# A change to a kernel

A Trainium2 kernel in Tile. Each change is traced through the code before it is run; then its result is given, and at the end why.

## The inputs

From the reference program:

~~~python
D_MODEL = 1024
BATCH = 1
SEQ = 512
DEPTH = 2
GRID_W = 64
CTX_LEN = 256
SSD_HEADS = 16
SSD_HEAD_DIM = 64
SSD_INNER = SSD_HEADS * SSD_HEAD_DIM
SSD_GROUPS = 2
SSD_STATE = 128
SSD_CONV = 5
SSD_CHUNK = 128
SSD_XBC = SSD_INNER + 2 * SSD_GROUPS * SSD_STATE
HG_HEADS = 8
HG_DK = 128
HG_DV = D_MODEL // HG_HEADS
HG_INNER_K = HG_HEADS * HG_DK
HG_INNER_V = HG_HEADS * HG_DV
HG_CHUNK = 64
IN_SIZES = (SSD_INNER, SSD_XBC, 2 * SSD_HEADS, HG_INNER_K, 2 * HG_INNER_K, HG_INNER_V, HG_INNER_V)
IN_TOTAL = sum(IN_SIZES)
MIX_OUT = SSD_INNER + HG_INNER_V
CONF_KERNEL = 31
D_FF = 2816
FFN_CONV = 3
N_EVEN = (DEPTH + 1) // 2
N_ODD = DEPTH // 2
ALPHA = (2 * DEPTH) ** 0.25
BETA = (8 * DEPTH) ** -0.25
EPS = 1e-5
F32 = jnp.float32
_first_inputs = first_inputs
_narrow_inputs = first_inputs
DEPTH_2 = 1
HEAD_DIM = 64
NSA_HEADS = 6
NSA_KV_HEADS = 2
NSA_GROUP = NSA_HEADS // NSA_KV_HEADS
RWKV_HEADS = 4
MOBA_HEADS = 6
D_NSA = NSA_HEADS * HEAD_DIM
CMP_LEN = 32
BIG = 1e9
def setup_inputs(seed=0):
    out = dict(first_inputs(seed))
    for name, value in second_inputs(seed + 1).items():
        if name != "x":
            out[name + "_2"] = value
    return out
def setup_inputs(seed=0):
    import zlib
    import numpy as np
    out = dict(_drawn_inputs(seed))
    spreads = {}
    factors = {'ssd_d': 8.0, 'nsa_cmp_pos_2': 2.858}
    for name, (base, spread) in spreads.items():
        noise = np.random.default_rng([zlib.crc32(name.encode()), seed]).standard_normal(out[name].shape)
        drawn = base * np.exp(spread * noise) if base else spread * noise
        out[name] = jnp.asarray(drawn.astype(out[name].dtype))
    for name, factor in factors.items():
        out[name] = (out[name] * factor).astype(out[name].dtype)
    return out
~~~

## The kernel

This version passes the check below. Parts that the changes do not touch are left out, as marked.

~~~python
import math
from contextlib import ExitStack, nullcontext
import itertools
import numpy as np
import concourse.bass as bass
import concourse.tile as tile
from concourse import mybir
F32 = mybir.dt.float32
F32R = mybir.dt.float32r
I32 = mybir.dt.int32
AF = mybir.ActivationFunctionType
OP = mybir.AluOpType
AX = mybir.AxisListType
P = 128
T = 512
TC = 256
# ... lines 17 to 35 left out
class Pack:
    def __init__(self):
        self.parts, self.at, self.n = [], {}, 0
    def add(self, name, a):
        self.at[name] = (self.n, a.shape[1])
        self.parts.append(a)
        self.n += a.shape[1]
def lay_out(i):
# ... lines 44 to 73 left out
    for nm, src in (("rmu", "mu"), ("rw0", "w0"), ("ra0", "a0"), ("rkk", "k_k"), ("rka", "k_a"), ("rrk", "r_k"),
                    ("rlw", "lnx_w"), ("rlb", "lnx_b")):
        pk.add(nm, _cols(g("rw_" + src)))
# ... lines 77 to 117 left out
    neg = np.float32(-1e30)
# ... lines 119 to 128 left out
class Norm:
# ... lines 130 to 135 left out
    def weights(self, pool, g, b):
# ... lines 137 to 148 left out
        nc.tensor.matmul(ps, K.cm("ones"), r, start=True, stop=True)
# ... lines 150 to 153 left out
    def tile(self, n, s, piv=(), free=False):
        K, nc = self.K, self.nc
        self.s.append(s)
        if self.mean:
            if n == 0:
                self.sh = sh = self.pool.tile([P, T], F32R, name="sh") if self.pool else K.t("sh", F32R)
                nc.scalar.copy(sh, s)
                pp = K.x("pp")
                nc.tensor.matmul(pp, K.mean128, sh, start=True, stop=True)
                self.piv = K.t("pv")
                nc.scalar.copy(self.piv, pp)
                for t in piv:
                    nc.gpsimd.tensor_sub(t, t, self.piv)
            if not free:
                nc.vector.tensor_sub(s, s, self.piv)
        q = K.t("q")
        nc.scalar.activation(q, s, AF.Square)
        G = nc.gpsimd
        if self.mean:
            self.plain(0, s, n)
        self.plain(3, q, n)
        if self.gb:
            self.weighed(1, s, n, 1)
            self.weighed(2, s, n, 2)
            self.weighed(4, q, n, 1)
# ... lines 179 to 206 left out
    def half(self, n, s, h):
        K, nc = self.K, self.nc
        mm = nc.tensor.matmul
        if h == 0 and len(self.s) < KD:
            self.s.append(s)
# ... lines 212 to 215 left out
        if n == self.n0:
            self.st[h] = K.x("st", (P, 2, 5))
            for i, j in enumerate(sorted(self.sums)):
# ... lines 219 to 231 left out
    def stats(self, h):
# ... lines 233 to 237 left out
        if not self.mean:
            nc.scalar.activation(ms, st[:, :, 3], AF.Sqrt, bias=K.epsc[:, self.eps:self.eps + 1], scale=1.0 / D)
# ... lines 240 to 243 left out
        V.scalar_tensor_tensor(ms, st[:, :, 3], 1.0 / D, ms, op0=OP.mult, op1=OP.subtract)
        nc.scalar.activation(ms, ms, AF.Sqrt, bias=K.epsc[:, self.eps:self.eps + 1])
# ... lines 246 to 248 left out
        if self.gb:
# ... lines 250 to 258 left out
            nc.scalar.activation(rs, v2, AF.Sqrt, bias=self.c[:, 2:3], scale=1.0 / D)
# ... lines 260 to 262 left out
    def spread(self, vs):
        K = self.K
        R = K.x("R", (P, len(vs), 256))
        for i, v in enumerate(vs):
            for c in range(2):
                self.nc.tensor.matmul(R[:, i, c * P:(c + 1) * P], v[:, c:c + 1].to_broadcast([P, P]), K.ident,
                                      start=True, stop=True)
        return [R[:, i] for i in range(len(vs))]
class Kern:
    def __init__(self, tc, ins, out, at, es, dbg=None):
# ... lines 273 to 283 left out
        self.psa = pool("psa", 1, bass.MemoryType.PSUM)
        self.aux = pool("aux", 3, bass.MemoryType.PSUM)
        self.consts()
    def pool(self, name, bufs, space=None, es=None, **kw):
        kw = dict(kw)
        if space is not None:
            kw["space"] = space
        return (es or self.es).enter_context(self.tc.tile_pool(name=name, bufs=bufs, **kw))
# ... lines 292 to 294 left out
    def consts(self):
# ... lines 296 to 299 left out
        self.ident = cst.tile([P, P], F32, name="ident")
        nc.gpsimd.memset(self.ident, 1.0)
        nc.gpsimd.affine_select(self.ident, self.ident, pattern=[[1, P]], base=0, channel_multiplier=-1,
# ... lines 303 to 315 left out
        self.identr = cst.tile([P, P], F32R, name="identr")
        nc.vector.tensor_copy(self.identr, self.ident)
# ... lines 318 to 321 left out
    def cm(self, name):
        j = ("le", "lt", "ge", "gt", "ones", "head", "su", "ui").index(name)
        return self.cmt[j // 4 * 4][:, j % 4]
# ... lines 325 to 348 left out
        mm = self.nc.tensor.matmul
        mm(acc, wl, xh, start=first, stop=False)
        mm(acc, wh, xh, start=False, stop=False)
        mm(acc, wh, xl, start=False, stop=last)
    def dense(self, w, n, kt, xh, xl, group=1, hook=None):
        accs = [self.acc() for _ in range(group)]
        for k0 in range(0, kt, 8):
            k1 = min(kt, k0 + 8)
            ws = []
            for g in range(group):
                ws.append(self.ready.pop() if self.ready else
# ... lines 360 to 376 left out
    def t(self, name, dt=F32):
        return self.tmp.tile([P, T], dt, name=name, tag="t", bufs=8)
# ... lines 379 to 388 left out
    def head_load(self, ws):
        r = []
        for i, w in enumerate(ws):
            self.soon = i in self.SOON_H
            r.append((self.acc(), *self.wload(w.rearrange("p k c -> p (k c)"), KD * P)))
        self.soon = 0
        return r
    def ahead(self, w):
        self.soon = self.SOON
        self.ready.append(self.wload(w.rearrange("p k c -> p (k c)"), KD * P))
# ... lines 399 to 406 left out
    def tail(self, norm, w, kt, xh, xl, resid, fin, nt, nxt=(), hook=None):
        ws, rs = {}, []
        for h, hs in enumerate(self.halves()):
# ... lines 410 to 427 left out
            rs.append(norm.stats(h))
# ... lines 429 to 434 left out
        for h, hs in enumerate(self.halves()):
# ... lines 436 to 439 left out
    def post_ln(self, norm, ab, g, b):
        nc = self.nc
        o = {}
        def fin(h, hs, rs, ns=range(KD)):
# ... lines 444 to 449 left out
            for n in ns:
# ... lines 451 to 454 left out
                nc.scalar.activation(t, s, AF.Identity, bias=B[:, n:n + 1], scale=A[:, n:n + 1])
# ... lines 456 to 460 left out
    def post_ln_rms(self, norm, g, b, gname):
        nc = self.nc
        o = {}
        def fin(h, hs, rs, ns=range(KD)):
# ... lines 465 to 468 left out
            for n in ns:
# ... lines 470 to 472 left out
                nc.scalar.activation(s, s, AF.Identity, bias=b[:, n:n + 1], scale=g[:, n:n + 1])
# ... lines 474 to 514 left out
    def ada_head(self, q):
        nc = self.nc
        pr = self.x("pr")
        for k in range(0, KD, 2):
# ... lines 519 to 521 left out
            for j in range(2):
                r = raw[:, j * 512:(j + 1) * 512]
                nc.tensor.matmul(pr[:2], self.sv[:, k + j], r, start=k + j == 0, stop=k + j == KD - 1)
# ... lines 525 to 529 left out
        row = self.t("adarow")
        nc.vector.tensor_copy(row[:2], pr[:2])
        for j in range(4):
            nc.tensor.transpose(pt[:, j], row[:2, j * P:(j + 1) * P], self.ident[:2, :2])
# ... lines 534 to 559 left out
    def ada_steps(self, gens):
        for q, f in enumerate(gens):
# ... lines 562 to 569 left out
    def fuse_mod(self, name, g, b, scale, shift):
        nc = self.nc
        ab = self.cst.tile([P, 16], F32, name=name)
        nc.vector.tensor_mul(ab[:, 0:8], g, scale)
        nc.vector.tensor_mul(ab[:, 8:16], b, scale)
        nc.vector.tensor_add(ab[:, 8:16], ab[:, 8:16], shift)
        return ab[:, 0:8], ab[:, 8:16]
    def modulated_inputs(self, first):
# ... lines 578 to 583 left out
        def load(half):
            for k in range(4 * half, 4 * half + 4):
# ... lines 586 to 592 left out
                for src, r in zip(("x", "ctx"), land[k]):
                    nc.sync.dma_start(r, self.i[src][:, k])
        def modulate(half):
            for k in range(4 * half, 4 * half + 4):
                for a, h, l in ((0, xh, xl), (1, ch, cl)):
                    r = land[k][a]
                    sc, sh = [self.hm[2 * b + half][:, a, k % 4:k % 4 + 1] for b in (1, 0)]
                    if a == 0:
                        nc.scalar.activation(r, r, AF.Identity, scale=sc, bias=sh)
# ... lines 602 to 642 left out
    def x(self, name="x", shape=(P, T)):
        return self.aux.tile(list(shape), F32, name=name, tag="x")
# ... lines 645 to 649 left out
                return e.value
    def par(self, a, every, b):
        done = used = 0
        for c in b:
            done += c
            while used * every < done and next(a, 0) is None:
                used += 1
    def ssd_dt(self, products):
# ... lines 658 to 667 stand in the diff
        self.wy = sp.tile([P, 4, M], F32, name="wy")
        self.dec = sp.tile([P, 4, M], F32, name="dec")
        a, c = self.drain(products)
        bias = self.col("dt_bias")[:M]
        xp = self.xbcp
        v = xp.tile([P, N], F32, name="dtv", tag="xbc", bufs=4)[:M]
        nc.vector.tensor_scalar(v[:, :T], a[:M], bias, None, op0=OP.add)
        nc.vector.tensor_scalar(v[:, T:], c[:M, :TC], bias, None, op0=OP.add)
        e = xp.tile([P, N], F32, name="dte", tag="xbc", bufs=4)[:M]
        u = xp.tile([P, N], F32, name="dtu", tag="xbc", bufs=4)[:M]
        nc.scalar.activation(e, v, AF.Abs)
        nc.scalar.activation(e, e, AF.Exp, scale=-1.0)
        nc.vector.tensor_scalar(u, e, 1.0, None, op0=OP.add)
        w = xp.tile([P, N], F32, name="dtw", tag="xbc", bufs=4)[:M]
        nc.vector.tensor_scalar(w, u, -1.0, None, op0=OP.add)
        nc.vector.tensor_sub(e, e, w)
        nc.scalar.activation(u, u, AF.Ln)
        nc.vector.tensor_add(u, u, e)
        nc.vector.scalar_tensor_tensor(v, v, 0.0, u, op0=OP.max, op1=OP.add)
        ea = sp.tile([M, 1], F32, name="ea")
        nc.scalar.activation(ea, self.col("a_log")[:M], AF.Exp)
# ... lines 689 to 702 stand in the diff
            for q in range(6):
                nc.tensor.transpose(pt[:, q], src[:, q * P:(q + 1) * P], self.ident[:M, :M])
            nc.vector.tensor_copy(dst, pt)
        pt = self.x("ptp", (P, 4, M))
        for q in range(4):
# ... lines 708 to 718 stand in the diff
        ones = self.cm("ones")
        for q in range(6):
            mm(pw[:, q, F], self.cm("gt"), at[:, q, F], start=True, stop=q != 4)
            if q == 4:
                mm(pw[:, q, F], ones, at[:, 5, F], start=False, stop=True)
            mm(pw[:, q, B], self.cm("lt"), at[:, q, B], start=True, stop=q != 5)
            if q == 5:
                mm(pw[:, q, B], ones, at[:, 4, B], start=False, stop=True)
        for q in range(4):
            mm(pw[:, 6 + q, F], self.cm("le"), at[:, q, F], start=True, stop=True)
            mm(pw[:, 6 + q, B], self.cm("ge"), at[:, q, B], start=True, stop=True)
        pd = self.x("pd", (P, 4, M))
        for q in range(4):
            mm(pd[:, q], ones, at[:, q], start=True, stop=True)
        for s in (F, B):
            nc.scalar.activation(self.ws[:, :, s], pw[:, 0:6, s], AF.Exp)
            nc.scalar.activation(self.wy[:, :, s], pw[:, 6:10, s], AF.Exp)
            nc.scalar.activation(self.dec[:, :, s], pd[:, :, s], AF.Exp)
            nc.vector.tensor_mul(self.ws[:, :, s], self.ws[:, :, s], self.dtt[:, :, s])
    def conv1(self, j, lat, ctx):
        nc = self.nc
        o = self.xbcp.tile([P, T + TC], F32, name="xbc", tag="xbc", bufs=4)
        for ps, o0, n in ((lat, 0, T), (ctx, T, TC)):
# ... lines 742 to 744 left out
            nc.scalar.activation(a, ps[:, :n], AF.Identity, bias=self.col("scb", j), scale=self.col("scw", 2 * 12 + j))
# ... lines 746 to 751 left out
    def ssd_inputs(self, g, sp):
# ... lines 753 to 756 left out
        bt = sp.tile([P, 6, P], F32, name="bt")
        for q0, n in ((0, 4), (4, 2)):
            pt = self.x("ptb")
            for q in range(n):
                nc.tensor.transpose(pt[:, q * P:(q + 1) * P], bT[:, (q0 + q) * P:(q0 + q + 1) * P], self.ident)
            nc.scalar.copy(bt[:, q0:q0 + n].rearrange("p a b -> p (a b)"), pt[:, :n * P])
        ct = sp.tile([P, T], F32, name="ct")
        nc.gpsimd.tensor_copy(ct, cT[:, :T])
        pc = self.x("pcb")
# ... lines 766 to 773 stand in the diff
            for q0, n in ((0, 4), (4, 2)):
                pt = self.x("ptx")
                for q in range(n):
                    nc.tensor.transpose(pt[:, q * P:(q + 1) * P], xT[:, (q0 + q) * P:(q0 + q + 1) * P], self.ident)
                nc.scalar.copy(xs[:, q0:q0 + n, j * P:(j + 1) * P], pt.rearrange("p (q c) -> p q c", c=P)[:, :n])
# ... lines 779 to 785 stand in the diff
        h3 = lambda v: v.rearrange("p (h c) -> p h c", c=64)
        y = self.y[g] = sp.tile([P, 4, 512], F32, name="y", bufs=1)
        for q in range(4):
            nc.gpsimd.tensor_mul(h3(y[:, q]), h3(xs[:, q]),
                                 self.dsk[:, 8 * g:8 * g + 8].unsqueeze(2).to_broadcast([P, 8, 64]))
        Ss = [sp.tile([P, 512], F32, name=f"S{d}", bufs=1) for d in range(2)]
        for d in range(2):
            pS = self.x("pS")
            for a, q in enumerate((4, 5)):
# ... lines 795 to 807 left out
                xw = self.t("xw")
                nc.vector.tensor_mul(h3(xw), h3(xs[:, q]), self.heads(self.ws, q, d, g))
                pS = self.x("pS")
                mm(pS, bt[:, q], xw, start=True, stop=True)
                nc.gpsimd.tensor_mul(h3(S), h3(S), self.heads(self.dec, q, d, g))
                nc.vector.tensor_add(S, S, pS)
        def part(h, w):
            py = self.x("py", (P, 4, 64))
            for q in range(4):
# ... lines 817 to 837 stand in the diff
                    part(*late)
                yield
            w = ws[0]
            nc.vector.tensor_add(w, w, ws[1])
            if not self.PYL:
                part(h, w)
            yield
            late = h, w
        if self.PYL:
            part(*late)
            yield
    def ssd_z(self, g, tile):
# ... lines 850 to 863 left out
        for q in range(4):
            z = tile()
            nc.scalar.activation(z, acc[q], AF.Silu)
            zs.append(z)
    def ssd_out(self, g):
        nc, sp = self.nc, self.ssdp
        y = self.y[g]
        ss = sp.tile([P, 4], F32, name="ss", bufs=2)
# ... lines 872 to 875 left out
        self.rsqrt(sp, ss, ss, 1.0 / 512, LN_EPS)
        for q in range(4):
            nc.vector.tensor_scalar(y[:, q], y[:, q], ss[:, q:q + 1], None, op0=OP.mult)
        for j in range(4):
            pt = self.x("pty")
            for q in range(4):
                nc.tensor.transpose(pt[:, q * P:(q + 1) * P], y[:, q, j * P:(j + 1) * P], self.ident)
            o = self.yc_tile()
            nc.scalar.activation(o, pt, AF.Identity, scale=self.col("ssd_nw", 4 * g + j))
# ... lines 885 to 892 left out
    def alt(self, t, first):
        def at(m, o=0, n=T):
            step = (T if first == 0 else -T) + m
            return bass.AP(tensor=t.tensor, offset=t.offset + first * T + o,
# ... lines 897 to 918 left out
    def hg_in(self, h):
# ... lines 920 to 922 left out
        for d in range(2):
            a, c = yield from self.dense2(i["wf"], 8 * d + h)
            nc.scalar.activation(f[:, d], a, AF.Sigmoid)
            nc.scalar.activation(kk[:, d], a, AF.Sigmoid, scale=-1.0)
            nc.scalar.activation(fc[:, d], c[:, :TC], AF.Sigmoid)
            nc.scalar.activation(kc[:, d], c[:, :TC], AF.Sigmoid, scale=-1.0)
# ... lines 929 to 934 left out
    def hg_head(self, h):
        nc, gp = self.nc, self.glap
        mm = nc.tensor.matmul
# ... lines 938 to 940 left out
        for d in range(2):
            sp = gp.tile([P, TC], F32, name="sp", bufs=1)
            rev = lambda a, o: bass.AP(tensor=a.tensor, offset=a.offset + o, ap=[a.ap[0], [-1, TC - 1]])
            if d == 0:
                nc.vector.memset(sp[:, TC - 1:], 1.0)
                nc.vector.tensor_tensor_scan(rev(sp, TC - 2), rev(fc[:, 0], TC - 1), self.zero.to_broadcast([P, TC - 1]), 1.0,
                                             op0=OP.mult, op1=OP.add)
            else:
                nc.vector.memset(sp[:, 0:1], 1.0)
                nc.vector.tensor_tensor_scan(sp[:, 1:], fc[:, 1, :TC - 1], self.zero.to_broadcast([P, TC - 1]), 1.0, op0=OP.mult,
                                             op1=OP.add)
            nc.gpsimd.tensor_mul(kc[:, d], kc[:, d], sp)
        pt = self.x("ptk")
        kt = gp.tile([P, 4, P], F32, name="kt", bufs=1)
        for d in range(2):
            for a in range(2):
                nc.tensor.transpose(pt[:, (2 * d + a) * P:(2 * d + a + 1) * P], kc[:, d, a * P:(a + 1) * P], self.ident)
# ... lines 958 to 970 left out
        pa = self.x("pa")
        for c in range(4):
            s = slice(c * P, (c + 1) * P)
            mm(pa[:, s], kcur[:, s], q[:, s], start=True, stop=True)
        nc.vector.tensor_mul(A, pa.rearrange("p (c t) -> p c t", t=P),
                             self.ident.unsqueeze(1).to_broadcast([P, 4, P]))
# ... lines 977 to 989 left out
        while m <= 64:
            pa = self.x("pa")
            for c in range(4):
                s = slice(c * P, (c + 1) * P)
                mm(pa[:, s], kcur[:, s], self.alt(qq, 1)(m, c * P, P), start=True, stop=True)
            nc.vector.copy_predicated(A2.rearrange("p (c t) -> p c t", t=P), self.lvl(m), pa.rearrange("p (c t) -> p c t", t=P))
            np_ = T // (2 * m)
            def half(t, o0, o1, e=m):
                return bass.AP(tensor=t.tensor, offset=t.offset + o0, ap=[t.ap[0], [T + o1 - o0, 2], [2 * m, np_], [1, m]])
            def sib(o0, o1):
                st = tv.ap[1][0]
                return bass.AP(tensor=tv.tensor, offset=tv.offset + o0,
# ... lines 1002 to 1016 left out
        for c in range(3):
            nc.tensor.transpose(pt[:, c * P:(c + 1) * P], kk[:, 0, c * P:(c + 1) * P], self.ident)
        k2 = gp.tile([P, 3, P], F32, name="k2f", bufs=1)
        nc.scalar.copy(k2, pt[:, :384].rearrange("p (a b) -> p a b", b=P))
        kt2.append(k2)
        pt = self.x("ptk2")
        for c in range(1, 4):
            nc.tensor.transpose(pt[:, (c - 1) * P:c * P], kk[:, 1, c * P:(c + 1) * P], self.ident)
        k2 = gp.tile([P, 3, P], F32, name="k2b", bufs=1)
        nc.scalar.copy(k2, pt[:, :384].rearrange("p (a b) -> p a b", b=P))
        kt2.append(k2)
        yield
        st = [[None] * 4, [None] * 4]
        for d in range(2):
            cur = s0[:, d]
            order = list(range(4)) if d == 0 else [3, 2, 1, 0]
            for n, c in enumerate(order):
# ... lines 1034 to 1051 left out
        p3 = lambda v: v.rearrange("p (c t) -> p c t", t=P)
        nc.vector.tensor_reduce(rs, p3(sq), axis=AX.X, op=OP.add)
        self.rsqrt(gp, rs, rs, 1.0 / P, LN_EPS)
        o = self.t("o")
        nc.vector.tensor_mul(p3(o), p3(po), rs.unsqueeze(2).to_broadcast([P, 4, P]))
# ... lines 1057 to 1059 left out
        for c in range(4):
            nc.tensor.transpose(pt[:, c * P:(c + 1) * P], o[:, c * P:(c + 1) * P], self.ident)
        y = self.yc_tile()
        nc.vector.scalar_tensor_tensor(y, pt, self.col("hg_nw", h), sg, op0=OP.mult, op1=OP.mult)
        self.put_yc(8 + h, y, nc.gpsimd)
        yield
    def lvl(self, m):
        j = int(math.log2(m))
        return self.lv[:, j].bitcast(I32).unsqueeze(1).to_broadcast([P, 4, P])
    SSD_EVERY = (2.4, 3.0)
    HG_EVERY = 2.2
# ... lines 1071 to 1076 stand in the diff
        right = dict(side="right", reuse_waits="tile")
        left = dict(reuse_waits="tile")
        self.ycd = self.pool("ycd", 1, bass.MemoryType.DRAM).tile([P, 12, T], F32, name="ycd")
        self.ycat = self.pool("ycat", 1, es=es, **right)
        self.yc, self.sin, self.y, self.zs, self.v, self.hin = {}, {}, {}, {}, {}, {}
        self.ctxp = self.pool("ctxp", 1, es=esc, **right)
        ess = ExitStack()
        self.ssdp = self.pool("ssdp", 1, es=ess, **right)
        self.xbcp = self.pool("xbcp", 1, es=esx, **left)
        pa = self.pool("ssda", 1, es=esa, **left)
        pb = self.pool("ssdb", 1, es=ess, **right)
        chain = lambda *g: (c for x in g for c in x)
        dt, s0 = self.dense2(self.i["wdt"], 0, 48), self.ssd_inputs(0, pa)
# ... lines 1090 to 1096 stand in the diff
        self.drain(self.ssd_out(0))
        esa.close()
# ... lines 1099 to 1105 stand in the diff
        self.drain(self.ssd_z(1, lambda: self.t("z")))
        self.drain(self.ssd_out(1))
        ess.close()
        esg.close()
        self.gbufs = 2
        self.glap = self.pool("glapb", 1, es=esg, **left)
        raw = lambda: self.glap.tile([P, T], F32, name="adaraw", bufs=2)
        ada = self.ada_steps([self.ada_rest(0, 4 + q, raw) for q in range(8)])
        def inputs(h):
            if h < 8:
                for n, c in enumerate(chain(self.hg_v(h // 2) if h % 2 == 0 else (), self.hg_in(h))):
# ... lines 1117 to 1135 left out
    def mix_split(self, k):
        nc = self.nc
        op, bufs = (self.outp, 7) if k < 15 else (self.outq, 1)
# ... lines 1139 to 1146 left out
        self.yh.append(a)
        self.yl.append(b)
    def mix_first(self, raw):
# ... lines 1150 to 1155 left out
        for n in range(self.FIRST):
            a = self.acc()
            self.mix_pre.append(a)
# ... lines 1159 to 1171 left out
    def mix_out(self):
# ... lines 1173 to 1181 left out
        for n, a in enumerate(self.mix_pre):
# ... lines 1183 to 1217 left out
    def conformer(self, xh, xl, x, pre):
# ... lines 1219 to 1230 left out
        for a in range(UB):
# ... lines 1232 to 1234 left out
            us.append(up)
# ... lines 1236 to 1242 left out
        def diag(n, j):
            dgs[n, j] = o = []
            for v in (w(j, n), wlo[:, j * 8 + n:j * 8 + n + 1]):
                d = cp.tile([P, P], F32R, name="dg", bufs=self.DG_BUFS)
                nc.scalar.activation(d, self.ident, AF.Identity, scale=v)
                o.append(d)
        def tap(pc, n, j, s, f):
            uh, ul = uhl[n]
            d = dgs[n, j]
            nc.tensor.matmul(pc, d[0], ul[:, s], start=f, stop=False)
            nc.tensor.matmul(pc, d[0], uh[:, s], start=False, stop=False)
            nc.tensor.matmul(pc, d[1], uh[:, s], start=False, stop=False)
        seq = [c for n in range(KD) for c in (8 + n, n)]
        ws = dict(zip(seq[3:], self.ready))
# ... lines 1257 to 1271 left out
        def glu(n, pg, pa):
            g = self.t("gate")
            nc.scalar.activation(g, pg, AF.Sigmoid, bias=self.col("cb1", 8 + n))
            up = us[n % UB]
            nc.vector.scalar_tensor_tensor(up[:, c15:c15 + T], pa, self.col("cb1", n), g, op0=OP.add, op1=OP.mult)
# ... lines 1277 to 1280 left out
            built.append(n)
        def inputs():
            accs = {}
            late = []
            for i, c in enumerate(seq):
                if i < 3:
                    accs[c] = pre.pop(0)
# ... lines 1288 to 1303 left out
                if i % 2:
# ... lines 1305 to 1307 left out
                    else:
                        late.append(f)
# ... lines 1310 to 1312 left out
        def bank(n):
            pc = self.x("pc")
            for j in range(self.TAPS_PE[n]):
                tap(pc, n, j, slice(j, j + T), j == 0)
                more(1)
                next(st, 0)
            if self.TAPS_PE[n] or n > 1:
                nc.tensor.matmul(pc, less, norm.sh, start=not self.TAPS_PE[n], stop=True)
            banks[n] = pc
        def conv(n):
# ... lines 1323 to 1328 left out
            pc = banks[n]
            pl, ts = None, []
            def scaled(k):
                if k < np_:
                    t = cp.tile([P, T], F32, name="ptap", bufs=4)
                    nc.scalar.activation(t, at(31 - np_ + k), AF.Copy, scale=w(31 - np_ + k, n))
                    ts.append(t)
            scaled(0)
            m = nv - 3
            for j in range(nv):
# ... lines 1339 to 1342 left out
                if j == 0 and n < 2:
                    nc.vector.tensor_scalar(pc, at(j), w(j, n), None, op0=OP.mult)
                else:
                    nc.vector.scalar_tensor_tensor(pc, at(j0 + j), w(j0 + j, n), pc, op0=OP.mult, op1=OP.add)
# ... lines 1347 to 1353 left out
            nc.vector.scalar_tensor_tensor(cvs[n], pc, self.col("cdb", n), pl, op0=OP.add, op1=OP.add)
# ... lines 1355 to 1366 left out
        def more(n):
            for _ in range(n):
                if order:
                    diag(*order.pop(0))
# ... lines 1371 to 1374 left out
        with self.tc.manual_schedule():
            for i, _ in enumerate(inputs()):
# ... lines 1377 to 1390 left out
            for n in whole:
                pc = self.acc()
                for j in range(31):
                    tap(pc, n, j, slice(j, j + T), j == 0)
                    more(1)
                    next(st, 0)
                nc.tensor.matmul(pc, less, norm.sh, start=False, stop=True)
                nc.scalar.activation(cvs[n], pc, AF.Identity, bias=self.col("cdb", n))
# ... lines 1399 to 1404 left out
        for h in range(2):
            pc = self.acc()[:, :T // 2]
            for j in range(31):
                tap(pc, n, j, slice(hs[h].start + j, hs[h].start + j + 256), j == 0)
            nc.tensor.matmul(pc, less, norm.sh[:, hs[h]], start=False, stop=True)
            nc.scalar.activation(cvs[n][:, hs[h]], pc, AF.Identity, bias=self.col("cdb", n))
            norm.half(n, cvs[n], h)
            rs.append(norm.stats(h))
# ... lines 1413 to 1415 left out
        for h, hs in enumerate(self.halves()):
            R, MR = rs[h]
            for n in range(KD):
# ... lines 1419 to 1421 left out
                nc.scalar.activation(s, s, AF.Silu, bias=self.col("clb", n), scale=self.col("clg", n))
# ... lines 1423 to 1435 left out
        for n in range(KD - nt):
            pd = pre.pop(0) if pre else self.dense(w2, n, KD, hh, hl)[0]
# ... lines 1438 to 1443 left out
    def rsqrt(self, pool, o, v, scale, eps):
# ... lines 1445 to 1448 left out
        V.tensor_scalar(x, v, scale, eps, op0=OP.mult, op1=OP.add)
# ... lines 1450 to 1472 left out
    def rwmix(self, o, j):
        nc = self.nc
        ps = self.pre.pop(0) if self.pre else self.dense(self.i["wrw"], j, KD, self.xh, self.xl)[0]
        nc.scalar.activation(o, ps, AF.Identity, scale=self.omu[:, j:j + 1])
        nc.vector.scalar_tensor_tensor(o[:, 1:], ps[:, :T - 1], self.col("rmu", j), o[:, 1:], op0=OP.mult, op1=OP.add)
    def rwkv_prep(self, hp):
        nc, rp = self.nc, self.rwp
        mm = nc.tensor.matmul
# ... lines 1481 to 1495 left out
        nc.scalar.activation(lw, p1, AF.Sigmoid, bias=self.col("rw0", hp))
        a = self.t("a")
        nc.scalar.activation(a, p2, AF.Sigmoid, bias=self.col("ra0", hp))
        for c in range(8):
            s = slice(c * 64, c * 64 + 64)
            V.tensor_tensor_scan(cu[:, s], self.ones.to_broadcast([P, 64]), lw[:, s], 0.0, op0=OP.mult, op1=OP.add)
        G.tensor_sub(lw, cu, lw)
        sq = self.t("sq")
        nc.scalar.activation(sq, k, AF.Square, scale=self.col("rkk", hp))
        pn = self.x("pn")
        mm(pn, self.cm("head"), sq, start=True, stop=True)
# ... lines 1507 to 1516 left out
        mm(pb, self.cm("head"), u, start=True, stop=True)
        ex = self.t("ex")
        nc.scalar.activation(ex, cu, AF.Exp, scale=-W2)
        nc.scalar.activation(bt, cu, AF.Exp, scale=W2)
        nc.scalar.activation(ar[:, 0], lw, AF.Exp, scale=-W2)
# ... lines 1522 to 1528 left out
        for n, (nm, src) in enumerate((("v", v), ("al", ar[:, 0]), ("b", bt), ("kt", k))):
            pt = self.x("ptr")
            for b in range(4):
                nc.tensor.transpose(pt[:, b * P:(b + 1) * P], src[:, b * P:(b + 1) * P], self.ident)
            o = rp.tile([P, 4, P], F32, name=f"tok{nm}{hp}")
            nc.scalar.copy(o, pt.rearrange("p (a b) -> p a b", b=P))
            tok[nm] = o
        V.tensor_mul(v, pb, v)
        return ar, bt, k, v, tok
    def rwkv_inv(self, pr, b):
        nc = self.nc
        mm = nc.tensor.matmul
# ... lines 1541 to 1543 left out
        bc = lambda m: m.unsqueeze(1).to_broadcast([P, 4, P])
        mat = lambda n: self.resp.tile([P, 4, P], F32, name=n, tag="res", bufs=10)
        lv = lambda j: bc(self.lv[:, j].bitcast(I32))
        su, ui = self.cm("su"), self.cm("ui")
        s = slice(b * P, (b + 1) * P)
        NT, MT, PT, QT = [mat(n) for n in ("NT", "MT", "PT", "QT")]
        for i, (p, h) in enumerate(hd):
            ar, bt, kt = pr[p][:3]
# ... lines 1552 to 1558 left out
        nc.scalar.copy(Tm, bc(self.ident))
        for j in range(6):
            Y = self.rwny[:, j % 2]
            py = self.x("pyy", (P, 4, P))
            for i in range(4):
                if j == 0:
                    nc.tensor.transpose(py[:, i], NT[:, i], self.ident)
# ... lines 1566 to 1572 left out
            for i in range(4):
                nc.tensor.transpose(pt[:, i], Tm[:, i], self.ident)
# ... lines 1575 to 1582 left out
    def rwkv_state(self, pr, b):
        nc, rp = self.nc, self.rwp
        mm = nc.tensor.matmul
# ... lines 1586 to 1588 left out
        tk = lambda nm, p, b, h, tp=slice(0, P): pr[p][4][nm][tp, b, hs[h]]
# ... lines 1590 to 1599 left out
        for i, (p, h) in enumerate(hd):
            mm(pm[:, i], MT[:, i], pr[p][4]["v"][:, b], start=True, stop=True)
# ... lines 1602 to 1605 left out
        for i, (p, h) in enumerate(hd):
# ... lines 1607 to 1610 left out
        for i, (p, h) in enumerate(hd):
# ... lines 1612 to 1617 left out
        for c in range(2):
# ... lines 1619 to 1621 left out
            for z in range(2):
                for p in range(2):
                    l = t1[:, p] if z == 0 else pr[p][0][:, 1, b * P:(b + 1) * P]
# ... lines 1625 to 1627 left out
            if b < 3 or c < 1:
                pS = self.x("pSr", (P, 2, P))
                for p in range(2):
                    tok = pr[p][4]
# ... lines 1632 to 1636 left out
                for h, e in zip(hs, (V, nc.gpsimd)):
                    e.tensor_mul(new[h, :, h], sw[h], self.wc[h, :, 2 * b + c:2 * b + c + 1].to_broadcast([64, 2, 64]))
# ... lines 1639 to 1641 left out
        for i, (p, h) in enumerate(hd):
            mm(po[:, i], QT[:, i], pr[p][4]["v"][:, b], start=True, stop=False)
# ... lines 1644 to 1647 left out
    def rwkv_blocks(self, pr):
        self.rwny = self.wp.tile([P, 2, 4, P], F32, name="rwny", tag="wl", bufs=3)
        yield from self.rwkv_inv(pr, 0)
        for b in range(4):
            st = self.rwkv_state(pr, b)
            next(st)
            nx = self.rwkv_inv(pr, b + 1) if b < 3 else iter(())
            for n, _ in enumerate(nx):
# ... lines 1656 to 1660 left out
            if b % 2:
                while self.y2 is None:
                    yield
                yield from self.rwkv_out(pr, b // 2)
                self.rw_half = b // 2
    def rwkv_out(self, pr, half):
        nc, rp = self.nc, self.rwp
        mm = nc.tensor.matmul
# ... lines 1669 to 1674 left out
        bc = lambda v: v.rearrange("p (q a) -> p q a", q=2).unsqueeze(3).to_broadcast([P, 2, 4, 64])
# ... lines 1676 to 1685 left out
        for hp in range(2):
            bv = pr[hp][3][:, hs]
            o = self.oall[:, hp, hs]
            pt = self.x("pto")
            for b in range(2):
                nc.tensor.transpose(pt[:, b * P:(b + 1) * P], o[:, b * P:(b + 1) * P], self.ident)
# ... lines 1692 to 1698 left out
    def att_ft(self, j, nm):
# ... lines 1700 to 1706 left out
        if nm[:2] in ("mk", "ks", "kw"):
            o = []
            for j in range(2):
# ... lines 1710 to 1713 left out
                o.append(t)
        else:
            o = (self.ring("mq") if nm[0] == "m" else self.t(nm + "T") if nm in ("kc", "vc") else
                 self.attp.tile([P, T], F32, name="ft" + nm))
            nc.scalar.copy(o, ps)
        self.ft[nm] = o
# ... lines 1720 to 1760 left out
    def compress_in(self, is_v, src):
# ... lines 1762 to 1764 left out
        for g in range(2):
# ... lines 1766 to 1768 left out
            for a in range(2):
                zi = bass.AP(tensor=z.tensor, offset=z.offset + 16 * a, ap=[z.ap[0], [2, 8], [16, 31]])
                nc.vector.tensor_add(zp[a][:, :, g], zi, pos[:, 8 * a:8 * a + 8].unsqueeze(2).to_broadcast([P, 8, 31]))
        return zp
    def compress(self, zp):
        nc, ap = self.nc, self.attp
        mm = nc.tensor.matmul
# ... lines 1776 to 1789 left out
        for j in range(4):
            nc.tensor.transpose(pt[:, 62 * j:62 * j + 62], hid[:, j * P:(j + 1) * P], self.ident[:62, :62])
# ... lines 1792 to 1812 left out
    def att_unit(self, tb, qk, one, v, gate, out, add=False):
# ... lines 1814 to 1820 left out
        for j, (q, h, k) in enumerate(qk):
# ... lines 1822 to 1826 left out
            nc.tensor.matmul(p[:, tb * P:], self.identr, self.mneg, start=False, stop=True, skip_group_check=True)
            ps.append(p)
# ... lines 1829 to 1836 left out
        for j in range(2):
# ... lines 1838 to 1840 left out
            nc.scalar.activation(e, ps[j], AF.Exp, bias=mx[:, j:j + 1], scale=0.125, accum_out=sm[:, j:j + 1])
            es.append(e)
# ... lines 1843 to 1847 left out
        for j0 in range(0, 2, m):
            p = self.acc()
            for j in range(j0, j0 + m):
                for b in range(tb + 1):
                    s = slice((j - j0) * w + b * P, (j - j0) * w + (b + 1) * P)
                    nc.tensor.transpose(p[:, s], es[j][:, b * P:(b + 1) * P], self.ident)
                    tt.append((j0 // m, s))
# ... lines 1855 to 1861 left out
        for i, (t, s) in enumerate(tt):
            j, b = divmod(i, tb + 1)
# ... lines 1864 to 1874 left out
    def att_cmp(self, tb, out, add):
# ... lines 1876 to 1878 left out
        for g in range(2):
# ... lines 1880 to 1886 left out
            nc.tensor.matmul(s3, self.identr, self.mcmp[:, tb:tb + 1].to_broadcast([P, 3, 32]), start=True, stop=False,
# ... lines 1888 to 1893 left out
            nc.vector.tensor_sub(e3, s3, mx.unsqueeze(2).to_broadcast([P, 3, 32]))
            nc.scalar.activation(e[:, :96], e[:, :96], AF.Exp, scale=0.125)
# ... lines 1896 to 1899 left out
            nc.vector.tensor_mul(e3, e3, sm.unsqueeze(2).to_broadcast([P, 3, 32]))
            for r in range(3):
                nc.tensor.transpose(p[:32, r * P:(r + 1) * P], e3[:, r], self.ident)
            t = self.t("ceT")
            nc.scalar.copy(t[:32, :384], p[:32, :384])
            tt.append(t)
            yield 1
        p = self.acc()
        for h in range(6):
            g, r = divmod(h, 3)
# ... lines 1910 to 1917 left out
    def att_norm(self, j, tbs, yas):
# ... lines 1919 to 1922 left out
        for a, ya in enumerate(yas):
# ... lines 1924 to 1926 left out
        if tbs[0] == 3:
            nc.scalar.activation(ss, ss, AF.Sqrt, bias=self.epsc[:, 1:2], scale=1.0 / 64)
# ... lines 1929 to 1932 left out
        for a, (tb, ya) in enumerate(zip(tbs, yas)):
            ts = slice(tb * P, (tb + 1) * P)
            y3 = h3(ya.rearrange("p a b -> p (a b)"))
            nc.vector.tensor_mul(y3, y3, ss[:, 6 * a:6 * a + 6].unsqueeze(2).to_broadcast([P, 6, 64]))
            p = self.acc()
            for c in range(3):
                nc.tensor.transpose(p[:, c * P:(c + 1) * P], ya[:, c], self.ident)
            for c in range(3):
                h, l = self.y2[5 * j + c]
                g = self.col(("nog", "mog")[j], c)
                nc.scalar.activation(h[:, ts], p[:, c * P:(c + 1) * P], AF.Copy, scale=g)
                nc.vector.scalar_tensor_tensor(l[:, ts], p[:, c * P:(c + 1) * P], g, h[:, ts], op0=OP.mult,
                                               op1=OP.subtract)
            yield 1
    def pipe(self, g):
        yield from self.stage(g)
        if len(self.late) > 1:
            yield from self.late.pop(0)
        if self.late:
            yield from self.stage(self.late[0])
        self.late.append(g)
# ... lines 1954 to 1958 left out
    def flush(self):
        if len(self.late) > 1:
            yield from self.late.pop(0)
        if self.late:
            yield from self.late.pop(0)
    def attention(self):
# ... lines 1965 to 1970 left out
        pieces = [self.att_ft(j, nm) for j, nm in ((8, "mq1"), (11, "mk1"), (9, "mq2"), (12, "mk2"), (5, "kc"), (6, "vc"),
                                                   (3, "ks"), (4, "kw"), (0, "q0"), (1, "q1"), (2, "q2"))] + [self.att_tok(1)]
        zp = []
        def filling():
            for f in pieces:
                yield from f
            for v in range(2):
                zp.append(self.compress_in(v, ft["vc" if v else "kc"]))
# ... lines 1979 to 1982 left out
        for n in range(3):
            while f"mk{n}" not in ft:
                yield next(fill)
            for tb in range(4):
                ts = slice(tb * P, (tb + 1) * P)
                q = self.att_q(ft[f"mq{n}"][:, ts], self.t)
                for c in self.pipe(self.att_unit(tb, [(q, j, ft[f"mk{n}"][j]) for j in range(2)], False,
# ... lines 1990 to 2007 left out
        for tb in range(4):
            ts = slice(tb * P, (tb + 1) * P)
            if 0 < tb < 3:
                ya.append(ya_tile())
            for i in range(6):
                r, g = divmod(i, 2)
# ... lines 2014 to 2017 left out
                yield from self.pipe(self.att_unit(tb, [(q, g, ft[nm][g]) for nm in ("ks", "kw")], True,
# ... lines 2019 to 2038 left out
    def wout_half(self, h):
# ... lines 2040 to 2042 left out
        for n in range(KD):
# ... lines 2044 to 2046 left out
            for j, k in enumerate((5, 6, 7, 3, 4, 0, 1, 2)):
# ... lines 2048 to 2055 left out
    def mixer2(self, x, xh, xl, pre):
        nc = self.nc
        self.xh, self.xl, self.pre = xh, xl, pre
        xs = self.pool("xsp", 1, bass.MemoryType.DRAM).tile([P, KD, T], F32, name="xs")
# ... lines 2060 to 2073 left out
        pr = [self.rwkv_prep(hp) for hp in range(2)]
# ... lines 2075 to 2077 left out
        rw = self.rwkv_blocks(pr)
# ... lines 2079 to 2083 left out
        for cost in self.attention():
            done += cost
            owed += cost / self.RW_EVERY[self.y2 is not None]
            while owed > 0 and next(rw, 0) is None:
# ... lines 2088 to 2102 left out
        for _ in rw:
# ... lines 2104 to 2116 left out
        rs.append(norm.stats(1))
        hd = self.head_load([self.i["wup2"][n] for n in (KF, 0, KF + 1)])
        for h, hs in enumerate(self.halves()):
# ... lines 2120 to 2124 left out
    def glu_ffn(self, x, xh, xl, pre):
# ... lines 2126 to 2131 left out
        for j in range(KF):
            pg = pre.pop(0) if pre else self.dense(w, KF + j, KD, xh, xl)[0]
            pu = pre.pop(0) if pre else self.dense(w, j, KD, xh, xl)[0]
# ... lines 2135 to 2260 left out
~~~

## The check

Each version is built for the chip and then run in the instruction-level simulator with its race detector on. The run must end, and the outputs must be finite and agree with the reference within bounds. A version can fail by a data race, a semaphore race, a deadlock, NaN or inf, wrong values, a read of memory that it has not written, or a refusal by the build. The simulator fills memory that was never written with NaN and refuses most reads of bytes that still belong to an earlier tile. Tile gives a tile its slot at its first write; tiles of one tag take their slots in the order in which the code first writes them, while other ready work may be reordered; a deadlock over slots is found when the kernel is built.

## Change 1, to the kernel above

~~~diff
--- before.py
+++ after.py
@@ -658,10 +658,7 @@
         nc, sp = self.nc, self.ssdp
         N = T + TC
         M = 48
-        self.rwhl = sp.tile([P, T], F32R, name="rwhl")
-        self.rsel = sp.tile([P, M], F32R, name="rsel")
-        for j in range(2):
-            nc.vector.tensor_copy(self.rsel[64 * j:64 * j + 64], self.ident[0:64, :M])
+        self.rwd = self.pool("rwd", 1, bass.MemoryType.DRAM).tile([M, T], F32, name="rwd")
         self.dtt = sp.tile([P, 6, M], F32, name="dtt")
         self.pcol = sp.tile([P, 4, M], F32, name="pcol")
         self.ws = sp.tile([P, 6, M], F32, name="ws")
@@ -689,14 +686,12 @@
         al = e
         nc.vector.tensor_scalar(al, v, ea, -1.0, op0=OP.mult, op1=OP.mult)
         rw = self.t("rw")
-        nc.vector.memset(rw[32:64], 0.0)
-        rwm, rw = rw[0:64], rw[:M]
+        rw = rw[:M]
         for q in range(4):
             s = slice(q * P, (q + 1) * P)
             nc.vector.tensor_tensor_scan(rw[:, s], self.cm("ones")[:M], al[:, s], 0.0, op0=OP.mult, op1=OP.add)
         nc.vector.tensor_sub(rw[32:48], rw[32:48], al[32:48, :T])
-        nc.scalar.copy(self.rwhl[0:64], rwm)
-        nc.vector.tensor_sub(self.rwhl[64:128], rwm, self.rwhl[0:64])
+        nc.sync.dma_start(self.rwd, rw)
         at = sp.tile([P, 6, M], F32, name="at")
         for src, dst in ((v, self.dtt), (al, at)):
             pt = self.x("ptd", (P, 6, M))
@@ -708,11 +703,10 @@
             nc.tensor.transpose(pt[:, q], rw[:, q * P:(q + 1) * P], self.ident[:M, :M])
         nc.vector.tensor_scalar(self.pcol[:, :, 0:32], pt[:, :, 0:32], -1.0, None, op0=OP.mult)
         nc.vector.tensor_copy(self.pcol[:, :, 32:48], pt[:, :, 32:48])
-        self.smask = []
-        for d, nm in enumerate(("le", "ge")):
-            mk = sp.tile([P, P], F32R, name=f"smask{d}")
-            nc.vector.tensor_scalar(mk, self.cm(nm), -1.0, (1e30, -1e30)[d], op0=OP.add, op1=OP.mult)
-            self.smask.append(mk)
+        ld = sp.tile([P, 4, M], F32, name="ld")
+        nc.vector.tensor_scalar(ld, self.dtt[:, 0:4], 1e-37, None, op0=OP.max)
+        nc.scalar.activation(ld, ld, AF.Ln)
+        nc.vector.tensor_add(self.pcol, self.pcol, ld)
         pw = self.x("pw", (P, 10, M))
         mm = nc.tensor.matmul
         F, B = slice(0, 16), slice(32, 48)
@@ -766,8 +760,10 @@
         for q in range(4):
             s = slice(q * P, (q + 1) * P)
             nc.tensor.matmul(pc[:, s], bT[:, s], cT[:, s], start=True, stop=True)
-        cb = sp.tile([P, T], F32, name="cb")
-        nc.scalar.copy(cb, pc)
+        cb = [sp.tile([P, T], F32, name=f"cb{d}") for d in range(2)]
+        p3 = lambda v: v.rearrange("p (c t) -> p c t", t=P)
+        for c, nm in zip(cb, ("le", "ge")):
+            nc.vector.tensor_mul(p3(c), p3(pc), self.cm(nm).unsqueeze(1).to_broadcast([P, 4, P]))
         xs = sp.tile([P, 6, 512], F32, name="xs")
         for j in range(4):
             xT = self.conv1(4 * g + j, *(yield from self.dense2(w, 4 * g + j)))
@@ -779,7 +775,7 @@
         self.sin[g] = bt, ct, cb, xs
     def heads(self, v, q, d, g):
         return v[:, q, 32 * d + 8 * g:32 * d + 8 * g + 8].unsqueeze(2).to_broadcast([P, 8, 64])
-    def ssd_group(self, g):
+    def ssd_group(self, g, tile):
         nc, sp = self.nc, self.ssdp
         bt, ct, cb, xs = self.sin[g]
         mm = nc.tensor.matmul
@@ -817,21 +813,28 @@
                 mm(py[:, q], w[:, q * P:(q + 1) * P], xs[:, q, h * 64:(h + 1) * 64], start=True, stop=True)
             yh = y[:, :, h * 64:(h + 1) * 64]
             nc.vector.tensor_add(yh, yh, py)
+        rows = []
+        def row(i):
+            if i < 16:
+                h, d = divmod(i, 2)
+                r = 32 * d + 8 * g + h
+                rows.append(tile())
+                nc.sync.dma_start(rows[-1], self.rwd[r:r + 1].to_broadcast([P, T]))
+        for i in range(self.ROWS):
+            row(i)
         late = None
         for h in range(8):
             ws = []
             for d in range(2):
                 r = 32 * d + 8 * g + h
-                pr = self.x("pr")
-                mm(pr, self.rsel[:, r:r + 1].to_broadcast([P, P]), self.rwhl, start=True, stop=False)
-                mm(pr.rearrange("p (c t) -> p c t", t=P), self.identr,
-                   self.smask[d].unsqueeze(1).to_broadcast([P, 4, P]), start=False, stop=True)
-                e = self.t("e")
+                e = rows.pop(0)
+                row(2 * h + d + self.ROWS)
                 for q in range(4):
                     s = slice(q * P, (q + 1) * P)
-                    nc.scalar.activation(e[:, s], pr[:, s], AF.Exp, bias=self.pcol[:, q, r:r + 1], scale=(1.0, -1.0)[d])
-                    nc.vector.scalar_tensor_tensor(e[:, s], e[:, s], self.dtt[:, q, r:r + 1], cb[:, s], op0=OP.mult,
-                                                   op1=OP.mult)
+                    nc.vector.tensor_scalar(e[:, s], e[:, s], self.pcol[:, q, r:r + 1], (80.0, -80.0)[d],
+                                            op0=(OP.add, OP.subtract)[d], op1=(OP.min, OP.max)[d])
+                nc.scalar.activation(e, e, AF.Exp, scale=(1.0, -1.0)[d])
+                nc.vector.tensor_mul(e, e, cb[d])
                 ws.append(e)
                 chunk(h // 2, d) if h % 2 == 0 else None
                 if self.PYL and late and d == self.PYL - 1:
@@ -1071,6 +1074,7 @@
     HY = 1
     KY = 1
     PYL = 2
+    ROWS = 2
     def mixer(self):
         nc = self.nc
         es, esc, esx, esa, esg = [ExitStack() for _ in range(5)]
@@ -1090,7 +1094,7 @@
         self.modulated_inputs([dt, s0])
         self.ssd_dt(dt)
         self.drain(s0)
-        s = self.ssd_group(0)
+        s = self.ssd_group(0, lambda: pa.tile([P, T], F32, name="er", bufs=4))
         xt = lambda: self.xbcp.tile([P, T + TC], F32, name="z", tag="xbc", bufs=4)[:, :T]
         self.par(s, self.SSD_EVERY[0], chain(self.ssd_inputs(1, pb), self.ssd_z(0, xt)))
         self.drain(s)
@@ -1099,7 +1103,7 @@
         esx.close()
         self.gbufs = 1
         self.glap = self.pool("glapa", 1, es=esg, **left)
-        s = self.ssd_group(1)
+        s = self.ssd_group(1, lambda: self.t("e"))
         hg = lambda h: chain(self.hg_in(h), (1.0 for _ in self.hg_head(h)))
         self.par(s, self.SSD_EVERY[1], chain(self.hg_v(0), hg(0), hg(1)))
         self.drain(s)
~~~

### Trace

1. The diff in order.
 - `ssd_dt` drops `rwhl`, `rsel` and their copies. It adds a DRAM tile `rwd` [48, 512].
 - The memset of `rw[32:64]` goes, and `rw` becomes 48 rows. `rwhl`'s two writes become `nc.sync.dma_start(self.rwd, rw)`.
 - `smask` goes. `ld` [P, 4, 48] is added, and ln(dt) is added into `pcol`.
 - `ssd_inputs`: one `cb` copy becomes two masked products, `cb0` and `cb1`.
 - `ssd_group(g, tile)`: a `row(i)` prefetch loads broadcast rows, and the PSUM tile `pr` with its two matmuls goes. Exponent, clamp, Exp and product run in place on the loaded row.
 - `mixer`: `ROWS = 2`. Group 0 takes tiles "er" (bufs 4 in `pa`), group 1 takes `self.t("e")` (tag "t", 8 slots).

2. Who writes `rw` before the DMA? The scan writes `rw[:, s]` for q = 0..3, that is columns 0..511 of all 48 rows, from `al[:, s]`. `al` is `e`, cut to `[:M]` and written over all N columns. The subtract touches rows 32:48 only. The memset served rows 48..63 of the 64-row copy, which no remaining line reads: the transposes take `rw[:, ...]` with `ident[:M, :M]`. All bytes sent to `rwd` are written.

3. Are the DRAM reads ordered after the store? The row load reads `self.rwd[r:r+1]`, where `rwd` is a pool tile, so the store and each load are a tracked write and read. The Trainium skill's page on DMA says two DMAs on one queue are not ordered and that the completion semaphore must be waited on. Here that wait is generated from the tile dependency. Highest index: g = 1, h = 7, d = 1 gives r = 32 + 8 + 7 = 47, inside 48 rows. The source repeats with step 0 over 128 destination partitions, and the same page allows a source to repeat. Each row is 2048 bytes contiguous.

4. Does `ld` read written data? `self.dtt[:, 0:4]` is filled by `nc.vector.tensor_copy(dst, pt)` in the loop above it, all 48 columns. Both `pcol` slices (0:32, 32:48) are written before the add. The floor 1e-37 gives ln of about -85, finite. Shapes are all [P, 4, 48].

5. Is the algebra preserved? Old, d = 0: exp(row_t + pcol_s) * dt_s * cb under mask le. New: row_t + (pcol_s + ln dt_s), min 80, Exp, times masked cb.
 Old, d = 1: exp(-row_t + pcol_s) * dt_s. New: `e` minus pcol, `max` -80, Exp with scale -1, which is exp(pcol_s + ln dt_s - row_t).
 The old mask was (le - 1) * 1e30 and (ge - 1) * -1e30, laid out as [P, 4, P] by `unsqueeze(1)`. The new products use the same layout and the same names.

6. Can the masked half give inf * 0? The exponent is at most 80, so Exp is at most about 5.5e34, finite in fp32, and the masked `cb` is exactly 0 there given finite `pc`. On the kept half the row difference is not positive, since `al` is negative, so the clamp matters only if ln dt exceeds 80. No NaN arises here.

7. Precision. The row formerly travelled as an F32R high and low part; now it is the fp32 value itself. ln and exp replace a multiplication by dt; the skill's ScalarE page gives exp a measured maximum of 165 ULP, already met by the old Exp. The added error in ln dt is small in absolute terms. This does not plausibly leave the bounds.

8. Are the new operands legal? `tensor_mul(p3(c), p3(pc), cm)` has one PSUM input and one SBUF input on VectorE, fp32, within the limit of one PSUM tensor. `tensor_scalar` takes a [P, 1] fp32 pointer and an immediate. `tensor_mul(e, e, cb[d])` has two SBUF inputs, both from partition 0. In-place operands coincide exactly rather than partially overlapping. `pc` is held until both products have read it, and Tile tracks that.

9. Slots of "er", four of them. Before h = 0: rows 0, 1.
 h = 0: rows 2 and 3 are allocated, and `late` holds row 0.
 h = 1, d = 0: row 4 needs the slot of row 0, which `part(*late)` still has to read, and that call stands later, at d = 1 (`PYL - 1`). Is this a cycle? `part` needs `w`, `xs` and a `py` slot. Row 4 is consumed only at h = 2. No x-tagged tile between them waits on row 4, because none of their users reads it. So `part` can go ahead and free the slot.
 Middle, h = 4, d = 0: row 10 takes the slot of row 6 (w of h = 3), freed by `part` at d = 1. The chunk's `pS` precedes that `py` in the x order, but it does not use row 10.
 Last, h = 7: `row(16)` and `row(17)` are skipped, and rows 14 and 15 are popped. The list never empties early.

10. Group 1 on tag "t". At d = 1 the live tiles are late w, ws[0], current e and two rows: five, plus `xw` in a chunk: six of 8. At a yield four remain, or three after the add. The earlier code held about two fewer. The interleaved `hg_head` also draws from this tag, for instance `o`, but several of its lines are left out, so how many tiles it holds over a yield cannot be counted. The printed part stays under 8.

11. Space. Right side: removed 2048 + 192 + 2 * 512 = 3264 bytes; added `ld` 768 and one more `cb` in `pb` 2048, together 2816. Net -448, so group 1 does not grow from these. Left side in group 0: `pa` grows by 2048 + 4 * 2048 = 10240 bytes, closed by `esa.close()` before `glapa` opens. The total there cannot be formed, since the weight pools are left out.

12. Removed users: `self.identr` stays defined for attention. `rwhl`, `rsel` and `smask` have no other reader in the printed lines. The removed `pr` tile frees a slot in the aux ring and drops no wait that others rely on. Every remaining consumer of `cb` indexes `cb[d]`.

13. Weighing. No certain fault appears. The riskiest new access is row 4's load into the slot of row 0 while `late` is pending; it closes because `part(*late)` does not depend on that row. What stays open is the "t" ring in group 1 and 10 KiB more in `pa`. The forecast is a pass.

Verdict before the run: it passes the check (chance of passing: 75 in 100).

### Result

The version passed the check. It also gave the right result on a Trainium2 chip.

## Why change 1 passed

A near version produced NaN or inf:

~~~text
NonfiniteError: dt.float32@er_1419_set:[[512, 128], [1, 128]]_acted has 450 nonfinite elements, 2.74658203125%
~~~

From that version to this one:

~~~diff
--- before.py
+++ after.py
@@ -832,6 +832,8 @@
                 for q in range(4):
                     s = slice(q * P, (q + 1) * P)
-                    nc.scalar.activation(e[:, s], e[:, s], AF.Exp, bias=self.pcol[:, q, r:r + 1], scale=(1.0, -1.0)[d])
-                nc.vector.scalar_tensor_tensor(e, e, 1e30, cb[d], op0=OP.min, op1=OP.mult)
+                    nc.vector.tensor_scalar(e[:, s], e[:, s], self.pcol[:, q, r:r + 1], (80.0, -80.0)[d],
+                                            op0=(OP.add, OP.subtract)[d], op1=(OP.min, OP.max)[d])
+                nc.scalar.activation(e, e, AF.Exp, scale=(1.0, -1.0)[d])
+                nc.vector.tensor_mul(e, e, cb[d])
                 ws.append(e)
                 chunk(h // 2, d) if h % 2 == 0 else None
~~~

The easiest place to break is the exponent on the masked half. The old code added `smask` terms of size 1e30, so Exp saw a huge negative number there. Now nothing masks before Exp. On the masked side the difference of running sums can be large and positive, and masking happens only afterwards, by zeros in `cb[d]`.

The line that keeps it right is the `nc.vector.tensor_scalar` with `(80.0, -80.0)[d]` and `op1=(OP.min, OP.max)[d]`, which stands before `nc.scalar.activation(e, e, AF.Exp, scale=(1.0, -1.0)[d])`. Exp of at most 80 is about 5.5e34, finite in fp32, and its product with an exact zero is zero. On the kept half the clamp acts only if ln dt exceeds 80.

The near version ran Exp first and limited with `1e30` and `op0=OP.min` afterwards. Its message names an `er` tile with 450 nonfinite elements, 2.74658203125%. That percentage makes the whole 16384, which is 128 by 128: one `e[:, s]` block, the size of a single Exp there. So the check stopped at the Exp output, before the `OP.min`; that these elements lie on the masked side is likely. That NaN or inf fails a version comes from the check; that this holds for a tile on the way, and not only for the outputs, comes from the message.

The trace in hindsight. Step 6 decided it: exponent at most 80, so a finite Exp meets an exact zero. No step's conclusion is false, but step 9 names slots by a fixed rotation that nothing shown supports. If a new tile takes any free slot, row 4 can take that of row 1, which is free after the add, and it is row 5 at h = 1, d = 1 that waits for `part(*late)`. Neither row is read before h = 2, so there is still no cycle. Recounted: highest row 32 + 8 + 7 = 47; right side -3264 + 2816 = -448 bytes; `pa` 2048 + 8192 = 10240 bytes.

Step 13 ranks the slot of row 0 as the riskiest access, whereas the near version's run points to the exponent that step 6 had already closed.

Step 10 (tiles of `hg_head` on tag "t") and step 11 (the total on the left side) rested on left-out lines; step 7 judged precision without a bound. The pass settles all three for this version, and the chip run gave the right result.

To carry over. When a change moves a causal mask from before an Exp to a product after it, check that the exponent is bounded before the Exp on the masked side too, since this check rejects an inf on the way even if a later `OP.min` would remove it.
